# A change to a kernel

A Trainium2 kernel in Tile. Each change is traced through the code before it is run; then its result is given, and at the end why.

## The inputs

From the reference program:

~~~python
D_MODEL = 2048
BATCH = 1
SEQ = 256
DEPTH = 1
DEC_BATCH = 8
DEC_SEQ = 8
PAST_LEN = 1024
PAGE_SIZE = 128
D_CONV = D_MODEL // 2
CONV_WIDTH = 3
HEAD_DIM = 64
N_HEADS = (D_MODEL // 2) // HEAD_DIM
N_KV_HEADS = N_HEADS // 4
GROUP = N_HEADS // N_KV_HEADS
D_ATTN = N_HEADS * HEAD_DIM
D_KV = N_KV_HEADS * HEAD_DIM
WINDOW = 128
NUM_BUCKETS = 32
MAX_DISTANCE = 128
D_FF = -(-8 * D_MODEL // (3 * 256)) * 256
EPS = 1e-6
SPLIT_SIZES = (D_CONV, D_CONV, D_CONV, D_ATTN, D_KV, D_KV, D_MODEL, D_MODEL)
D_IN_PROJ = 3 * D_CONV + D_ATTN + 2 * D_KV + 2 * D_MODEL
kernel_name = 'hybrid_shortconv_swa_sink_decoder_step'
_drawn_inputs = setup_inputs
def setup_inputs(seed: int = 0) -> dict:
    key = jax.random.key(seed)
    ks = jax.random.split(key, 20)
    f32 = jnp.float32
    wc = min(WINDOW, PAST_LEN)
    def nrm(k, shape, scale):
        return jax.random.normal(k, shape, f32) * scale
    return {
        'x_prompt': nrm(ks[0], (BATCH, SEQ, D_MODEL), 1.0),
        'x_sample': nrm(ks[1], (DEC_BATCH, DEC_SEQ, D_MODEL), 1.0),
        'cache_k': nrm(ks[2], (DEPTH, DEC_BATCH, wc, N_KV_HEADS, HEAD_DIM), 1.0),
        'cache_v': nrm(ks[3], (DEPTH, DEC_BATCH, wc, N_KV_HEADS, HEAD_DIM), 1.0),
        'state_conv': nrm(ks[4], (DEPTH, DEC_BATCH, CONV_WIDTH - 1, D_CONV), 1.0),
        'rel_bias': nrm(ks[5], (NUM_BUCKETS, N_HEADS), 0.5),
        'w_in': nrm(ks[6], (DEPTH, D_MODEL, D_IN_PROJ), D_MODEL ** -0.5),
        'w_conv': nrm(ks[7], (DEPTH, CONV_WIDTH, D_CONV), CONV_WIDTH ** -0.5),
        'w_conv_out': nrm(ks[8], (DEPTH, D_CONV, D_MODEL), D_CONV ** -0.5),
        'sinks': nrm(ks[9], (DEPTH, N_HEADS), 0.5),
        'w_attn_out': nrm(ks[10], (DEPTH, D_ATTN, D_MODEL), D_ATTN ** -0.5),
        'w_o': nrm(ks[11], (DEPTH, D_MODEL, D_MODEL), D_MODEL ** -0.5),
        'g_mix': 1.0 + nrm(ks[12], (DEPTH, D_MODEL), 0.02),
        'g_ffn': 1.0 + nrm(ks[13], (DEPTH, D_MODEL), 0.02),
        'w_gate': nrm(ks[14], (DEPTH, D_MODEL, D_FF), D_MODEL ** -0.5),
        'w_up': nrm(ks[15], (DEPTH, D_MODEL, D_FF), D_MODEL ** -0.5),
        'w_down': nrm(ks[16], (DEPTH, D_FF, D_MODEL), D_FF ** -0.5),
        'g_final': 1.0 + nrm(ks[17], (D_MODEL,), 0.02),
    }
def setup_inputs(seed=0):
    import zlib
    import numpy as np
    out = dict(_drawn_inputs(seed))
    spreads = {}
    factors = {'sinks': 8.0, 'g_ffn': 4.149, 'g_final': 2.825}
    for name, (base, spread) in spreads.items():
        noise = np.random.default_rng([zlib.crc32(name.encode()), seed]).standard_normal(out[name].shape)
        drawn = base * np.exp(spread * noise) if base else spread * noise
        out[name] = __import__('jax').numpy.asarray(drawn.astype(out[name].dtype))
    for name, factor in factors.items():
        out[name] = (out[name] * factor).astype(out[name].dtype)
    return out
~~~

## The kernel

This version passes the check below. Parts that the changes do not touch are left out, as marked.

~~~python
import math
from contextlib import ExitStack
import concourse.bass as bass
import concourse.tile as tile
from concourse import mybir
from concourse._compat import with_exitstack
F32 = mybir.dt.float32
F32R = mybir.dt.float32r
AF = mybir.ActivationFunctionType
ALU = mybir.AluOpType
AX = mybir.AxisListType
PSUM = bass.MemoryType.PSUM
D = 2048
TP, NB, TS = 256, 8, 8
T = TP + NB * TS
DC = 1024
NH, NKV, HD, GRP = 16, 4, 64, 4
DKV = NKV * HD
WIN = 128
NBK = 32
FF = 5632
EPS = 1e-6
NEG = -1.0e30
P = 128
KC = D // P
CW = 256
KT = 4
O_B, O_C, O_H, O_Q = 0, DC, 2 * DC, 3 * DC
O_K = O_Q + NH * HD
O_V = O_K + DKV
O_GC = O_V + DKV
O_GA = O_GC + D
EL = 384
LAG = 3
TOK = [(0, 128), (128, 128), (256, 64)]
@with_exitstack
def hybrid_layer(ctx: ExitStack, tc: tile.TileContext, a: dict, o: list):
    nc = tc.nc
    y_p, y_s, nk_p, nv_p, ncv_p, nk_s, nv_s, ncv_s = o
    w_in = a["w_in"][0]
    w_co = a["w_conv_out"][0]
    w_ao = a["w_attn_out"][0]
    w_o = a["w_o"][0]
    w_g = a["w_gate"][0]
    w_u = a["w_up"][0]
    w_d = a["w_down"][0]
    cst = ctx.enter_context(tc.tile_pool(name="cst", bufs=1))
    wp = ctx.enter_context(tc.tile_pool(name="wp", bufs=3))
    wk = ctx.enter_context(tc.tile_pool(name="wk", bufs=2))
    acc = ctx.enter_context(tc.tile_pool(name="acc", bufs=4, space=PSUM))
    aux = ctx.enter_context(tc.tile_pool(name="aux", bufs=4, space=PSUM))
    dr = ctx.enter_context(tc.tile_pool(name="dr", bufs=1, space=bass.MemoryType.DRAM))
    def ps_acc(name):
        return acc.tile([P, 512], F32, tag="acc", name=name)
    def ps_aux(name):
        return aux.tile([P, 512], F32, tag="aux", name=name)
    uid = [0]
    def u(s):
        uid[0] += 1
        return f"{s}_{uid[0]}"
    def after(*marks):
        es = ExitStack()
        for m in marks:
            es.enter_context(tc.issue_after(m.ins))
        return es
    UL = TP + 2 + NB * (TS + 2)
    def tmp(tag, name):
        return wk.tile([P, UL], F32, tag=tag, name=u(name))
    def raw_tile():
        return wp.tile([P, KT, CW], F32, tag="wraw", name=u("wraw"), bufs=4)
    def part_tiles():
        hi = wp.tile([P, KT, CW], F32R, tag="whi", name=u("whi"), bufs=3)
        lo = wp.tile([P, KT, CW], F32R, tag="wlo", name=u("wlo"), bufs=3)
        return hi, lo
    def split_to(hi, lo, src):
        last["hi"] = nc.scalar.activation(hi, src, AF.Copy)
        last["lo"] = nc.vector.tensor_sub(lo, src, hi.bitcast(F32))
    def load_cols(w, k0, n, c0, behind=()):
        raw = raw_tile()
        mark["load"] = nc.sync.dma_start(
            raw[:, :n, :],
            w[k0 * P:(k0 + n) * P, c0:c0 + CW].rearrange("(k p) n -> p k n", p=P),
        )
        hi, lo = part_tiles()
        with after(*behind):
            split_to(hi[:, :n, :], lo[:, :n, :], raw[:, :n, :])
        return hi, lo
    mark = {}
    side_work = [None]
    pending = []
    last = {}
    def tick():
        if side_work[0] is not None:
            with after(*last.values()):
                next(side_work[0], None)
    def passes(order, end):
        seq, low = [], []
        for k, c in order:
            if end and low and low[-1][1] != c:
                seq, low = seq + low, []
            seq += [(k, c, 0), (k, c, 1)]
            low.append((k, c, 2))
            if len(low) > LAG:
                seq.append(low.pop(0))
        return seq + low
    def product(load, nk, xh, xl, name, tiles=None, loaded=None):
        ps = [ps_acc(u(name)) for _ in range(2)]
        k0 = 0
# ... lines 109 to 118 left out
                last["mm"] = nc.tensor.matmul(
                    ps[c][:, :T], w[:, k, c * P:(c + 1) * P], x(kc),
                    start=(kc == 0 and i == 0), stop=(kc == nk - 1 and i == 2),
                )
# ... lines 123 to 127 left out
        return ps
    def flip(ap):
        *rest, (step, n) = ap.ap
        return bass.AP(ap.tensor, ap.offset + (n - 1) * step, [*rest, (-step, n)])
    ident = cst.tile([P, P], F32, name="ident")
    busy = cst.tile([P, 512], mybir.dt.bfloat16, name="busy")
    busy_in = nc.vector.memset(busy, 1.0)
    ones = cst.tile([P, P], F32, name="ones")
    with after(busy_in):
        nc.vector.memset(ones, 1.0)
    vecs = cst.tile([P, 56], F32, name="vecs")
    g_mix = vecs[:, 0:16]
    g_ffn = vecs[:, 16:32]
    wcv = vecs[:, 32:56]
    st_sb = cst.tile([P, 8, 2 * NB], F32, name="st_sb")
    sink_bc = cst.tile([P, NH], F32, name="sink_bc")
    nsink = cst.tile([P, NH], F32, name="nsink")
    sink_s = cst.tile([P, 1], F32, name="sink_s")
    bias_s = cst.tile([P, WIN + TS], F32, name="bias_s")
    blk = cst.tile([64, NB], F32, name="blk")
    rb = cst.tile([P, T], F32, name="rb")
    rbsq = cst.tile([P, T], F32, name="rbsq")
    rbq = cst.tile([P, T], F32, name="rbq")
    def rstd_of(ss, shape, name, pool, out=None):
        v = pool.tile(shape, F32, tag=f"rs_v{shape[1]}", name=u(name))
        nc.vector.tensor_scalar(v, ss, 1.0 / D, EPS, op0=ALU.mult, op1=ALU.add)
        return inv_root(v, shape, name, pool, out)
    def inv_root(v, shape, name, pool, out=None):
        s = pool.tile(shape, F32, tag=f"rs_s{shape[1]}", name=u(name))
        r = pool.tile(shape, F32, tag=f"rs_r{shape[1]}", name=u(name))
        last["root"] = nc.scalar.activation(s, v, AF.Sqrt)
        nc.vector.reciprocal(r, s)
        nc.vector.scalar_tensor_tensor(s, r, -0.5, r, op0=ALU.mult, op1=ALU.mult)
        nc.vector.tensor_mul(s, s, v)
        out = r if out is None else out
        last["inv"] = nc.vector.scalar_tensor_tensor(out, s, 1.5, r, op0=ALU.add, op1=ALU.mult)
        return out
    xp = ctx.enter_context(tc.tile_pool(name="xp", bufs=1))
    xh_t = xp.tile([P, KC, T], F32R, tag="xh", name="xh_t")
    xl_t = xp.tile([P, KC, T], F32R, tag="xl", name="xl_t")
    hT = xp.tile([P, KC, T], F32, name="hT")
    e_scr = dr.tile([NH, EL], F32, name="e_scr")
    def xh(kc):
        return xh_t[:, kc, :]
    def xl(kc):
        return xl_t[:, kc, :]
    def in_pair(c0, name, **kw):
        return product(lambda k0, n: load_cols(w_in, k0, n, c0), KC, xh, xl, name, **kw)
    zp = ExitStack()
    zz = zp.enter_context(tc.tile_pool(name="zz", bufs=1, side="right"))
    qs = zz.tile([P, 2, NB, GRP * TS], F32, name="qs")
    kT = zz.tile([P, 2, T], F32, name="kT")
    vT = zz.tile([P, 2, T], F32, name="vT")
    vn = [zz.tile([P, DKV], F32, name=f"vn{t}") for t in range(3)]
    sp = ExitStack()
    st = sp.enter_context(tc.tile_pool(name="st", bufs=1))
    vrow = st.tile([56, P], F32, name="vrow")
    g_in = nc.gpsimd.dma_start(vrow[0:16, :], a["g_mix"][0].rearrange("(k p) -> k p", p=P))
    with after(g_in):
        nc.gpsimd.memset(ident, 0.0)
    ident_in = nc.gpsimd.affine_select(
        out=ident, in_=ident, compare_op=ALU.not_equal, fill=1.0, base=0, pattern=[[-1, P]],
        channel_multiplier=1,
    )
    xs = [st.tile([P, D], F32, name=f"x{t}") for t in range(3)]
    nc.vector.memset(xs[2][64:, :], 0.0)
    XB = [2, 2, 4, 4, 4]
    def x_load(i):
        cs = slice(sum(XB[:i]) * P, sum(XB[:i + 1]) * P)
        for t, (t0, tn) in enumerate(TOK):
            src = a["x_prompt"][0, t0:t0 + tn, :] if t < 2 else a["x_sample"].flatten_outer_dims()
            eng = nc.scalar if (i, t) in ((0, 1), (0, 2), (1, 2)) else nc.sync
            eng.dma_start(xs[t][:tn, cs], src[:, cs])
    x_load(0)
    wm = ps_aux("wm")
    for _ in range(7):
        nc.tensor.matmul(wm, busy[:, :P], busy, start=True, stop=True)
    def x_turn(kc, pt, tiles=range(3)):
        for t in tiles:
            last["x"] = nc.tensor.transpose(pt[:, t * P:(t + 1) * P], xs[t][:, kc * P:(kc + 1) * P], ident)
    def x_first():
        pts = [ps_aux(u("pt")) for _ in range(2)]
        for kc in range(2):
            x_turn(kc, pts[kc], (0, 1))
        with after(last["x"]):
            last["x"] = nc.tensor.matmul(wm, busy[:, :P], busy, start=True, stop=True)
        for kc in range(2):
            with after(last["x"]):
                x_turn(kc, pts[kc], (2,))
        last.pop("x")
        return pts
    def x_prep(kc, pt=None):
        if pt is None:
            pt = ps_aux(u("pt"))
            with after(last["mm"]):
                x_turn(kc, pt)
            last.pop("x")
        if kc == 0:
            pv = ps_aux("pv")
            nc.tensor.transpose(pv[:, 0:16], vrow[0:16, :], ident[:16, :16])
            mark["g"] = nc.vector.tensor_copy(g_mix, pv[:, 0:16])
            m1 = nc.vector.tensor_scalar(xh_t[:, kc, :], pt[:, :T], g_mix[:, kc:kc + 1], None, op0=ALU.mult)
        else:
            m1 = nc.scalar.activation(xh_t[:, kc, :], pt[:, :T], AF.Copy, scale=g_mix[:, kc:kc + 1])
        with after(*(mark[0][1:] if kc == 1 else ())):
            m2 = nc.vector.scalar_tensor_tensor(
                xl_t[:, kc, :], pt[:, :T], g_mix[:, kc:kc + 1], xh_t[:, kc, :].bitcast(F32),
                op0=ALU.mult, op1=ALU.subtract,
            )
        mark[kc] = (m1, m2)
        with after(*((last["lo"],) if kc < 2 and "lo" in last else ())):
            for k, p in [(kc, pt)] if kc > 1 else [(0, mark["pt"]), (1, pt)] if kc else ():
                nc.vector.tensor_copy(hT[:, k, :], p[:, :T])
        mark["pt"] = pt
    CK = 2 * DKV
    def load_kv(k0, n):
        raw = wp.tile([P, KT // 2, CK], F32, tag="wraw", name=u("wraw"), bufs=4)
        nc.sync.dma_start(
            raw[:, :n, :], w_in[k0 * P:(k0 + n) * P, O_K:O_K + CK].rearrange("(k p) n -> p k n", p=P)
        )
        hi = wp.tile([P, KT // 2, CK], F32R, tag="whi", name=u("whi"), bufs=3)
        lo = wp.tile([P, KT // 2, CK], F32R, tag="wlo", name=u("wlo"), bufs=3)
        with after(mark[1][0] if k0 == 2 else mark[k0][0], mark[k0][1]):
            split_to(hi[:, :n, :], lo[:, :n, :], raw[:, :n, :])
        return hi, lo
    def kv_product(tiles, x_after):
        ps = [ps_acc(u("kv")) for _ in range(4)]
        k0 = 0
        pts = x_first()
        x_prep(0, pts[0])
        for i, n in enumerate(tiles):
            hi, lo = load_kv(k0, n)
            if i == 0:
                x_prep(1, pts[1])
            for b in x_after.get(i, ()):
                x_load(b)
            order = [(k, c) for k in range(n) for c in range(4)]
            if k0 + n == KC:
                order.sort(key=lambda kc: kc[1])
            for k, c, m in passes(order, k0 + n == KC):
                kc = k0 + k
                if k0 + n == KC and (k, c, m) == (0, 2, 0):
                    tick()
                if k0 and (k, c, m) == (0, 3 if n > 1 else 1, 0) and k0 + n < KC:
                    x_prep(k0 + n)
                    x_prep(k0 + n + 1)
                    tick()
                w, x = ((hi, xh), (hi, xl), (lo, xh))[m]
                with after(*((mark["prb"],) if k0 + n == KC and c == 3 else ())):
                    last["mm"] = nc.tensor.matmul(
                        ps[c][:, :T], w[:, k, c * P:(c + 1) * P], x(kc),
                        start=(kc == 0 and m == 0), stop=(kc == KC - 1 and m == 2),
                    )
            k0 += n
            if i == 0:
                tick()
        return ps
    srow = st.tile([2 * NB, DC], F32, name="srow")
    rel = st.tile([NBK, NH], F32, name="rel")
    oh = st.tile([NBK, WIN], F32, name="oh")
    sk = a["sinks"]
    gate = st.tile([P, 1], F32, name="gate")
    def small_loads():
        behind = nc.gpsimd.tensor_copy(gate, xh_t[:, 3, 0:1].bitcast(F32))
        with after(behind):
            nc.gpsimd.dma_start(rel, a["rel_bias"])
            nc.gpsimd.dma_start(oh, a["c_onehot"])
            nc.gpsimd.dma_start(sink_bc, sk[0].partition_broadcast(P))
            nc.gpsimd.dma_start(sink_s, bass.AP(sk.tensor, sk.offset, [[1, NH], [0, TS], [1, 1]]))
            nc.gpsimd.dma_start(vrow[16:32, :], a["g_ffn"][0].rearrange("(k p) -> k p", p=P))
            nc.gpsimd.dma_start(vrow[32:56, :], a["w_conv"][0].rearrange("j (c p) -> (j c) p", p=P))
            nc.gpsimd.dma_start(srow, a["state_conv"][0].rearrange("b j d -> (b j) d"))
            nc.gpsimd.dma_start(blk, a["c_block"])
    ss = st.tile([P, 3, 4], F32, name="ss")
    nc.vector.memset(ss, 0.5)
    def squares(*parts):
        for h, t in parts:
            tn = TOK[t][1]
            junk = wk.tile([P, 512], F32, tag="junk", name=u("junk"), bufs=1)
            nc.scalar.activation(
                junk[:tn, :], xs[t][:tn, h * 512:(h + 1) * 512], AF.Square, accum_out=ss[:tn, t, h:h + 1]
            )
    def start_rest():
        yield
        small_loads()
        yield
        with after(mark[3][0]):
            squares((0, 0), (0, 1))
        yield
        squares((0, 2), (1, 0))
        yield
        squares((1, 1), (1, 2))
        pw = ps_aux("pw")
        nc.tensor.transpose(pw[:, 0:56], vrow, ident[:56, :56])
        nc.vector.tensor_copy(vecs[:, 16:56], pw[:, 16:56])
        yield
        squares((2, 0), (2, 1), (2, 2))
        nc.vector.tensor_scalar(nsink, sink_bc, -1.0, None, op0=ALU.mult)
        pe_ = ps_aux("pe_")
        nc.tensor.matmul(pe_[:NH, :WIN], rel, oh, start=True, stop=True)
        e_sb = st.tile([NH, EL], F32, name="e_sb")
        nc.vector.memset(e_sb, NEG)
        nc.vector.tensor_copy(e_sb[:, WIN - 1:2 * WIN - 1], pe_[:NH, :WIN])
        nc.gpsimd.dma_start(e_scr, e_sb)
        yield
        squares((3, 0), (3, 1), (3, 2))
        s3 = st.tile([P, 3], F32, name="s3")
        nc.vector.tensor_reduce(s3, ss, axis=AX.X, op=ALU.add)
        pst = ps_aux("pst")
        for c in range(8):
            nc.tensor.transpose(
                pst[:, c * 16:(c + 1) * 16], srow[:, c * P:(c + 1) * P], ident[:16, :16]
            )
        nc.vector.tensor_copy(st_sb.rearrange("p c s -> p (c s)"), pst[:, 0:128])
        nc.gpsimd.dma_start(
            bias_s, bass.AP(e_scr.tensor, e_scr.offset + WIN - TS, [[EL, NH], [1, TS], [1, WIN + TS]])
        )
        yield
        r3 = rstd_of(s3, [P, 3], "r3", st)
        yield
        prb = ps_aux("prb")
        mark["rb"] = prb
        for t, (t0, tn) in enumerate(TOK):
            dg = st.tile([P, P], F32, name=f"dg{t}")
            nc.vector.tensor_scalar(dg[:tn, :tn], ident[:tn, :tn], r3[:tn, t:t + 1], None, op0=ALU.mult)
            mark["prb"] = nc.tensor.matmul(
                prb[:, t0:t0 + tn], ones[:tn, :], dg[:tn, :tn], start=True, stop=True
            )
    side_work[0] = start_rest()
    ps_kv = kv_product([1, 1] + [2] * 7, {0: (1,), 2: (2,), 3: (3,), 4: (4,)})
    for _ in side_work[0]:
        pass
    nc.vector.tensor_copy(rb, mark["rb"][:, :T])
    for c in range(2):
        nc.vector.tensor_mul(kT[:, c, :], ps_kv[c][:, :T], rb)
    for c in range(2):
        nc.vector.tensor_mul(vT[:, c, :], ps_kv[2 + c][:, :T], rb)
    nc.vector.tensor_scalar(rbq, rb, HD ** -0.5, None, op0=ALU.mult)
    nc.vector.tensor_mul(rbsq, rb, rb)
    sp.close()
    yp = ExitStack()
    yy = yp.enter_context(tc.tile_pool(name="yy", bufs=1))
    cv_h = yy.tile([P, 8, T], F32R, name="cv_h")
    cv_l = yy.tile([P, 8, T], F32R, name="cv_l")
    at_h = yy.tile([P, 8, T], F32R, name="at_h")
    at_l = yy.tile([P, 8, T], F32R, name="at_l")
    g18 = yy.tile([P, 8, 2 + 2 * NB], F32, name="g18")
    pr_p = ExitStack()
    pr = pr_p.enter_context(tc.tile_pool(name="pr", bufs=1, side="right"))
    k2 = pr.tile([P, NKV, 2, TP], F32R, name="k2")
    k2h, k2l = k2[:, :, 0], k2[:, :, 1]
    def q2(ch, par):
        return (at_h, at_l)[par][:, ch, 0:TP]
    def kv_natural(t):
        t0, tn = TOK[t]
        pk = ps_aux(u("pk"))
# ... lines 384 to 389 left out
        if t > 0:
            kn = zz.tile([P, DKV], F32, tag="kn", name=u("kn"), bufs=2)
# ... lines 392 to 400 left out
    def cache_shift():
        for b in range(0, NB, 2):
            for dst, src in ((nk_s, a["cache_k"]), (nv_s, a["cache_v"])):
                with after(mark["load"]):
                    nc.sync.dma_start(
                        dst[0, b:b + 2, 0:WIN - TS].rearrange("b t h d -> t b (h d)"),
                        src[0, b:b + 2, TS:WIN].rearrange("b t h d -> t b (h d)"),
                    )
                yield
    PARTS = ((0, 0, WIN), (1, WIN, 3 * WIN))
    def bias_load(kv, gp):
        bias = pr.tile([P, 2, 2 * WIN], F32, tag="bias", name=u("bias"), bufs=2)
        nc.gpsimd.dma_start(
            bias,
            bass.AP(
                e_scr.tensor, e_scr.offset + (kv * GRP + gp * 2) * EL, [[1, P], [EL, 2], [1, 2 * WIN]]
            ),
        )
        return bias
    def prompt_scores(kv, gp, bias):
        j, par = kv // 2, kv % 2
        s = pr.tile([P, 2, 3 * WIN], F32, tag="s", name=u("s"), bufs=3)
# ... lines 423 to 441 left out
    def prompt_softmax(kv, gp, s):
        h0 = kv * GRP + gp * 2
        mx = wk.tile([P, 2, 2], F32, tag="mx", name=u("mx"))
        den = wk.tile([P, 2, 2], F32, tag="den", name=u("den"))
        es = wk.tile([P, 2, 2], F32, tag="es", name=u("es"))
        for i, k0, k1 in PARTS:
# ... lines 448 to 453 left out
        for i, k0, k1 in PARTS:
# ... lines 455 to 461 left out
    def prompt_norm(s, den, es):
        nc.vector.tensor_add(den, den, es)
        nc.vector.reciprocal(den, den)
        for i, k0, k1 in PARTS:
            for gi in range(2):
                nc.vector.tensor_scalar(
                    s[:, gi, k0:k1], s[:, gi, k0:k1], den[:, i, gi:gi + 1], None, op0=ALU.mult
                )
    def prompt_pt(s):
        pt = pr.tile([P, 3, 2 * WIN], F32, tag="pT", name=u("pT"), bufs=4)
        pa, pb = ps_aux(u("pp")), ps_aux(u("pp"))
        for gi in range(2):
            for kb in range(3):
                o0 = (kb % 2) * 256 + gi * WIN
                nc.tensor.transpose(
                    (pa if kb < 2 else pb)[:, o0:o0 + WIN], s[:, gi, kb * WIN:(kb + 1) * WIN], ident
                )
        nc.scalar.activation(pt[:, 0:2, :], pa.rearrange("p (b q) -> p b q", b=2), AF.Copy)
        nc.vector.tensor_copy(pt[:, 2, :], pb[:, 0:256])
        return pt
    def prompt_pv(j, gp, pts):
        po = ps_aux(u("po"))
        steps = ((0, 0, 0, True, True), (1, 0, 1, True, False), (1, 1, 2, False, True))
# ... lines 485 to 491 left out
        src = po.rearrange("p (b g q) -> p g b q", b=2, g=2)
# ... lines 493 to 497 left out
    def prompt_attention():
        units = [(j * 2 + par, gp) for j in range(2) for gp in range(2) for par in range(2)]
        bias, sc, sm, pts = {}, {}, {}, {}
        bias[0] = bias_load(*units[0])
        for i in range(len(units) + 3):
# ... lines 503 to 508 left out
            if i >= 3 and (i - 3) % 4 == 3:
                for n in (i - 5, i - 3):
                    kv, gp = units[n]
                    prompt_pv(kv // 2, gp, (pts.pop(n - 1), pts.pop(n)))
            if 0 <= i - 2 < len(units):
                pts[i - 2] = prompt_pt(sc.pop(i - 2))
            yield
            if 0 <= i - 1 < len(units):
                prompt_norm(sc[i - 1], *sm.pop(i - 1))
            if i >= len(units):
                yield
    W2 = WIN + TS
    def sample_attention(sm):
        def keys(b):
            ck = sm.tile([P, DKV], F32, tag="ckv", name=u("ck"), bufs=8)
            nc.gpsimd.dma_start(ck, a["cache_k"][0, b].rearrange("t h d -> t (h d)"))
            return ck
        def keys_t(b, ck):
            kf = sm.tile([P, 2, W2], F32, tag="kf", name=u("kf"), bufs=4)
            pk = ps_aux(u("pck"))
            for j in range(2):
                nc.tensor.transpose(pk[:, j * P:(j + 1) * P], ck[:, j * P:(j + 1) * P], ident)
            nc.scalar.activation(kf[:, :, 0:WIN], pk[:, 0:256].rearrange("p (j k) -> p j k", j=2), AF.Copy)
            nc.scalar.activation(kf[:, :, WIN:W2], kT[:, :, TP + b * TS:TP + (b + 1) * TS], AF.Copy)
            return kf
        s = sm.tile([P, NB, W2], F32, name="s_s")
        cks = {b: keys(b) for b in range(NB)}
        yield
        kfs = {}
        for base in range(0, NB + 3, 3):
            if base > 0:
                ps = ps_aux(u("pss"))
                for b in range(base - 3, min(base, NB)):
                    kf = kfs.pop(b)
                    o0 = (b - base + 3) * W2
                    for kv in range(NKV):
                        j, par = kv // 2, kv % 2
                        rows = slice(par * 64, par * 64 + 64)
                        nc.tensor.matmul(
                            ps[kv * 32:(kv + 1) * 32, o0:o0 + W2], qs[rows, j, b, :], kf[rows, j, :],
                            start=True, stop=True,
                        )
                n = min(base, NB) - base + 3
                nc.vector.tensor_add(
                    s[:, base - 3:base - 3 + n, :], ps[:, 0:n * W2].rearrange("p (b k) -> p b k", b=n),
                    flip(bias_s).unsqueeze(1).to_broadcast([P, n, W2]),
                )
            for b in range(base, min(base + 3, NB)):
                kfs[b] = keys_t(b, cks.pop(b))
            yield
            yield
        def vals(b):
            cv = sm.tile([P, DKV], F32, tag="ckv", name=u("cv"), bufs=8)
            nc.gpsimd.dma_start(cv, a["cache_v"][0, b].rearrange("t h d -> t (h d)"))
            return cv
        cvs = {b: vals(b) for b in range(NB)}
        mx = wk.tile([P, NB], F32, tag="smx", name="smx")
        den = wk.tile([P, NB], F32, tag="sden", name="sden")
        es = wk.tile([P, NB], F32, tag="ses", name="ses")
        nc.vector.tensor_reduce(mx, s, axis=AX.X, op=ALU.max)
# ... lines 569 to 581 left out
        pn = sm.tile([P, NB, TS], F32, name="pnew")
        nc.vector.tensor_copy(pn, s[:, :, WIN:W2])
        yield
        ptw = sm.tile([P, NB * P], F32, name="ptw")
# ... lines 586 to 592 left out
        pns = sm.tile([64, P], F32, name="pns")
        nc.vector.tensor_copy(pns, pp[:64, 0:P])
        ptn = sm.tile([64, NB, P], F32, name="ptn")
# ... lines 596 to 628 left out
    def keys_twice():
        for kv in range(NKV):
            j, r0 = kv // 2, kv % 2 * 64
            src = kT[r0:r0 + 64, j, 0:TP]
            for o0 in (r0, 64 - r0):
                nc.scalar.activation(k2h[o0:o0 + 64, kv, :], src, AF.Copy)
            for o0 in (r0, 64 - r0):
                nc.vector.tensor_sub(k2l[o0:o0 + 64, kv, :], src, k2h[r0:r0 + 64, kv, :].bitcast(F32))
            yield
    def kv_work():
        for t in range(3):
            kv_natural(t)
            yield
        yield from keys_twice()
    def attention():
        yield from prompt_attention()
        pr_p.close()
        with tc.tile_pool(name="sm", bufs=1, side="right") as sm:
            yield from sample_attention(sm)
# ... lines 648 to 685 left out
    for cp in range(4):
        c_sb = []
        ps = in_pair(O_C + cp * CW, "C")
# ... lines 689 to 692 left out
        ps = in_pair(O_H + cp * CW, "H")
# ... lines 694 to 719 left out
        ps = in_pair(O_B + cp * CW, "B")
        for c in range(2):
# ... lines 722 to 729 left out
            split_to(cv_h[:, ch, :], cv_l[:, ch, :], t[:, :T])
    left = sum(1 for _ in side_work[0])
    assert left == 0, left
    side_work[0] = None
    zp.close()
    mp_ = ExitStack()
    mm = mp_.enter_context(tc.tile_pool(name="mm", bufs=1, side="right"))
    m_h = mm.tile([P, KC, T], F32R, name="m_h")
    m_l = mm.tile([P, KC, T], F32R, name="m_l")
    n18 = mm.tile([2 + 2 * NB, DC], F32, name="n18")
    def conv_state():
        for h in range(2):
            pg = ps_aux(u("pg"))
            for i in range(4):
                nc.tensor.transpose(pg[:18, i * P:(i + 1) * P], g18[:, h * 4 + i, :], ident)
            nc.vector.tensor_copy(n18[:, h * 512:(h + 1) * 512], pg[:18, :])
        yield
        nc.gpsimd.dma_start(ncv_p[0, 0], n18[0:2, :])
        nc.gpsimd.dma_start(ncv_s[0].rearrange("b j d -> (b j) d"), n18[2:18, :])
        yield
        yield from cache_shift()
    side_work[0] = conv_state()
    def load_ao(c0):
        def load(k0, n):
            j = k0 // KT
            raw = raw_tile()
            for par in range(2):
                r0 = (2 * j + par) * GRP * HD
                nc.sync.dma_start(
                    raw[par * 64:(par + 1) * 64, :, :],
                    w_ao[r0:r0 + GRP * HD, c0:c0 + CW].rearrange("(g d) n -> d g n", d=HD),
                )
            hi, lo = part_tiles()
            split_to(hi, lo, raw)
            return hi, lo
        return load
    for mp in range(8):
        c0 = mp * CW
# ... lines 768 to 775 left out
        ps = product(
            lambda k0, n: load_cols(w_co, k0, n, c0), 8,
            lambda k: cv_h[:, k, :], lambda k: cv_l[:, k, :], "yc",
        )
        for c in range(2):
            nc.vector.tensor_mul(sg["gc", c], ps[c][:, :T], sg["gc", c])
        ps = product(
            load_ao(c0), 8, lambda k: at_h[:, k, :], lambda k: at_l[:, k, :], "ya",
        )
# ... lines 785 to 790 left out
    hp = ctx.enter_context(tc.tile_pool(name="hp", bufs=1))
    hacc = hp.tile([P, T], F32, name="hacc")
    rb2 = hp.tile([P, T], F32, name="rb2")
    hh_t = xp.tile([P, KC, T], F32R, tag="xh", name="hh_t")
    hl_t = xp.tile([P, KC, T], F32R, tag="xl", name="hl_t")
    for mp in range(8):
        c0 = mp * CW
        ps = product(
            lambda k0, n: load_cols(w_o, k0, n, c0), KC,
            lambda k: m_h[:, k, :], lambda k: m_l[:, k, :], "wo",
        )
# ... lines 802 to 816 left out
    fp = ctx.enter_context(tc.tile_pool(name="fp", bufs=1))
    op = ctx.enter_context(tc.tile_pool(name="op", bufs=1))
    FH = (28, 16)
    LOWS = (((P, T, T), (0, P, 512)), ((TP, T, T), (P, TP, 384), (0, P, 512)))
    ylow = op.tile([P, D], F32, name="ylow")
    def down(half, c0, nch):
        nf, f0, w = FH[half], half * FH[0], nch * P
        kt = KT * CW // w
        ps = [ps_acc(u("dn")) for _ in range(nch)]
# ... lines 826 to 829 left out
        for i, k0s in enumerate(sets):
            parts = {}
            for k0 in k0s:
                raw = wp.tile([P, kt, w], F32, tag="wraw", name=u("wraw"), bufs=4)
# ... lines 834 to 836 left out
                hi = wp.tile([P, kt, w], F32R, tag="whi", name=u("whi"), bufs=3)
                lo = wp.tile([P, kt, w], F32R, tag="wlo", name=u("wlo"), bufs=3)
# ... lines 839 to 856 left out
                    last["mm"] = nc.tensor.matmul(
                        ps[c][:, :T], parts[k][1][:, cs], a_t[:, k, 0:T], start=False, stop=k == nf - 1
                    )
# ... lines 860 to 872 left out
    for half in range(2):
        f0 = 0 if half == 0 else FH[0]
        nf = FH[half]
        a_big = fp.tile([P, FH[0], 2 * T], F32R, tag="at", name=u("a_t"))
# ... lines 877 to 904 left out
                    last["lo"] = nc.vector.tensor_sub(
                        a_t[:, f, d0:d0 + t1 - t0], gs[c][:, t0:t1], a_t[:, f, t0:t1].bitcast(F32)
                    )
        if half == 1:
            ya = xp.tile([P, 2, D], F32, tag="xh", name="ya")
            yb = xp.tile([P, 2, D], F32, tag="xl", name="yb")
# ... lines 911 to 913 left out
            NSQ = KC - 1
            ssf = op.tile([P, 3, NSQ], F32, name="ssf")
            nc.vector.memset(ssf, 1.0)
            def row_squares(t, i, src):
                tn, n = TOK[t][1], src.shape[-1]
                jk = tmp("td", "jk")
                nc.scalar.activation(jk[:tn, :n], src, AF.Square, accum_out=ssf[:tn, t, i:i + 1])
            def to_rows(k):
                pt = ps_aux(u("fa"))
                dst = [pt[:tn, t * P:(t + 1) * P] for t, (t0, tn) in enumerate(TOK)]
                for t, (t0, tn) in enumerate(TOK):
                    nc.tensor.transpose(dst[t], hT[:, k, t0:t0 + tn], ident)
                return dst
            def rows_of(mp):
                pc = [to_rows(mp * 2 + c) for c in range(2)]
                dst0 = [p[0] for p in pc]
                for c in range(2):
                    k = mp * 2 + c
                    ks = slice(k * P, (k + 1) * P)
                    pc[c][0] = y_sb[0][:, ks]
                    nc.vector.tensor_add(pc[c][0], dst0[c], ylow[:, ks])
                    for t in range(3):
                        row_squares(t, k, pc[c][t])
                    for t, (t0, tn) in enumerate(TOK):
                        nc.vector.tensor_mul(y_sb[t][:tn, ks], pc[c][t], gfb[:tn, ks])
            warm = op.tile([P, 1], F32, name="warm")
            with after(last["sig"]):
                nc.scalar.activation(warm, ones[:, 0:1], AF.Sqrt)
        for c0, nch in [(c0, 4) for c0 in range(0, D, 512)] if half == 0 else ((0, 4), (512, 4), (1024, 4), (1536, 2)):
# ... lines 943 to 949 left out
    s14 = op.tile([P, 3], F32, name="s14")
    h14 = op.tile([P, 3], F32, name="h14")
# ... lines 952 to 967 left out
        ps = ps_acc(u("dr"))
        t0, tn = TOK[t]
# ... lines 970 to 991 left out
                last["mm"] = nc.tensor.matmul(
                    ps[:, :CW], x, w, start=(t == 2 and k == 0 and m == 0),
                    stop=(k == nf - 1 and m == len(ms) - 1),
                )
        return ps
    def finish_row(t, ps):
        tn = TOK[t][1]
# ... lines 999 to 1008 left out
        v, s, r = (op.tile([P, 1], F32, name=u(n)) for n in ("vf", "sf", "rf"))
# ... lines 1010 to 1016 left out
    for t in (0, 2, 1):
        tn = TOK[t][1]
        y = y_sb[t][:tn]
        ps = row_product(t)
# ... lines 1021 to 1030 left out
        if t == 1:
# ... lines 1032 to 1037 left out
            send(256, 1024)
        else:
            mul(0, 1024)
            act(1024, e0)
            send(0, 1024)
        nc.vector.scalar_tensor_tensor(y[:, es], yl, r, gl[:tn], op0=ALU.mult, op1=ALU.mult)
        send(1408 if t == 1 else 1024, D)
_INS = ['x_prompt', 'x_sample', 'cache_k', 'cache_v', 'state_conv', 'rel_bias', 'w_in', 'w_conv',
        'w_conv_out', 'sinks', 'w_attn_out', 'w_o', 'g_mix', 'g_ffn', 'w_gate', 'w_up', 'w_down', 'g_final']
_OUTS = [(1, TP, D), (NB, TS, D), (1, 1, WIN, NKV, HD), (1, 1, WIN, NKV, HD), (1, 1, 2, DC),
         (1, NB, WIN, NKV, HD), (1, NB, WIN, NKV, HD), (1, NB, 2, DC)]
def _bucket(dist):
    half = NBK // 2
    if dist < half:
        return dist
    return min(half + int(math.log(dist / half) / math.log(WIN / half) * (NBK - half)), NBK - 1)
def kernel(**inputs):
    import numpy as _np
    import concourse.bacc as _bacc
    import concourse.tile as _tile
    from concourse import mybir as _mybir
    from concourse.bass_utils import run_bass_kernel_spmd as _run
    onehot = _np.zeros((NBK, WIN), _np.float32)
    for c in range(WIN):
        onehot[_bucket(c), c] = 1.0
    block = _np.zeros((64, NB), _np.float32)
    for r in range(64):
        block[r, r // TS] = 1.0
    nc = _bacc.Bacc("TRN2", target_bir_lowering=False, num_devices=1)
    arrays, args, outs = {}, {}, []
    for name, v in [(n, inputs[n]) for n in _INS] + [("c_onehot", onehot), ("c_block", block)]:
        v = _np.ascontiguousarray(v)
        arrays[f"in_{name}_dram"] = v
        args[name] = nc.dram_tensor(f"in_{name}_dram", v.shape, _mybir.dt.from_np(v.dtype), kind="ExternalInput").ap()
    for i, shape in enumerate(_OUTS):
        outs.append(nc.dram_tensor(f"out_{i}_dram", shape, F32, kind="ExternalOutput").ap())
    with _tile.TileContext(nc) as tc:
        hybrid_layer(tc, args, outs)
    r = _run(nc, [arrays], core_ids=[0])
    return tuple(r.results[0][f"out_{i}_dram"] for i in range(len(_OUTS)))
~~~

## The check

Each version is built for the chip and then run in the instruction-level simulator with its race detector on. The run must end, and the outputs must be finite and agree with the reference within bounds. A version can fail by a data race, a semaphore race, a deadlock, NaN or inf, wrong values, a read of memory that it has not written, or a refusal by the build. The simulator fills memory that was never written with NaN and refuses most reads of bytes that still belong to an earlier tile. Tile gives a tile its slot at its first write; tiles of one tag take their slots in the order in which the code first writes them, while other ready work may be reordered; a deadlock over slots is found when the kernel is built.

## Change 1, to the kernel above

~~~diff
--- before.py
+++ after.py
@@ -32,11 +32,13 @@
 O_GA = O_GC + D
 EL = 384
 LAG = 3
+VW = 56
+XB = [1, 1, 2, 2, 2, 2, 2, 4]
 TOK = [(0, 128), (128, 128), (256, 64)]
 @with_exitstack
 def hybrid_layer(ctx: ExitStack, tc: tile.TileContext, a: dict, o: list):
     nc = tc.nc
-    y_p, y_s, nk_p, nv_p, ncv_p, nk_s, nv_s, ncv_s = o
+    y_p, y_s, nk_p, nv_p, nk_s, nv_s, ncv = o
     w_in = a["w_in"][0]
     w_co = a["w_conv_out"][0]
     w_ao = a["w_attn_out"][0]
@@ -135,10 +137,6 @@
     ones = cst.tile([P, P], F32, name="ones")
     with after(busy_in):
         nc.vector.memset(ones, 1.0)
-    vecs = cst.tile([P, 56], F32, name="vecs")
-    g_mix = vecs[:, 0:16]
-    g_ffn = vecs[:, 16:32]
-    wcv = vecs[:, 32:56]
     st_sb = cst.tile([P, 8, 2 * NB], F32, name="st_sb")
     sink_bc = cst.tile([P, NH], F32, name="sink_bc")
     nsink = cst.tile([P, NH], F32, name="nsink")
@@ -165,7 +163,9 @@
     xp = ctx.enter_context(tc.tile_pool(name="xp", bufs=1))
     xh_t = xp.tile([P, KC, T], F32R, tag="xh", name="xh_t")
     xl_t = xp.tile([P, KC, T], F32R, tag="xl", name="xl_t")
-    hT = xp.tile([P, KC, T], F32, name="hT")
+    xv = xp.tile([P, VW + KC * T], F32, name="xv")
+    g_mix, g_ffn, wcv = xv[:, 0:16], xv[:, 16:32], xv[:, 32:VW]
+    hT = xv[:, VW:].rearrange("p (k t) -> p k t", k=KC)
     e_scr = dr.tile([NH, EL], F32, name="e_scr")
     def xh(kc):
         return xh_t[:, kc, :]
@@ -181,84 +181,47 @@
     vn = [zz.tile([P, DKV], F32, name=f"vn{t}") for t in range(3)]
     sp = ExitStack()
     st = sp.enter_context(tc.tile_pool(name="st", bufs=1))
-    vrow = st.tile([56, P], F32, name="vrow")
-    g_in = nc.gpsimd.dma_start(vrow[0:16, :], a["g_mix"][0].rearrange("(k p) -> k p", p=P))
-    with after(g_in):
-        nc.gpsimd.memset(ident, 0.0)
-    ident_in = nc.gpsimd.affine_select(
+    def x_load(i):
+        c0, c1 = (VW + sum(XB[:j]) * T if j else 0 for j in (i, i + 1))
+        nc.sync.dma_start(xv[:, c0:c1], a["x_v"][:, c0:c1])
+    x_load(0)
+    nc.gpsimd.memset(ident, 0.0)
+    nc.gpsimd.affine_select(
         out=ident, in_=ident, compare_op=ALU.not_equal, fill=1.0, base=0, pattern=[[-1, P]],
         channel_multiplier=1,
     )
-    xs = [st.tile([P, D], F32, name=f"x{t}") for t in range(3)]
-    nc.vector.memset(xs[2][64:, :], 0.0)
-    XB = [2, 2, 4, 4, 4]
-    def x_load(i):
-        cs = slice(sum(XB[:i]) * P, sum(XB[:i + 1]) * P)
-        for t, (t0, tn) in enumerate(TOK):
-            src = a["x_prompt"][0, t0:t0 + tn, :] if t < 2 else a["x_sample"].flatten_outer_dims()
-            eng = nc.scalar if (i, t) in ((0, 1), (0, 2), (1, 2)) else nc.sync
-            eng.dma_start(xs[t][:tn, cs], src[:, cs])
-    x_load(0)
     wm = ps_aux("wm")
     for _ in range(7):
         nc.tensor.matmul(wm, busy[:, :P], busy, start=True, stop=True)
-    def x_turn(kc, pt, tiles=range(3)):
-        for t in tiles:
-            last["x"] = nc.tensor.transpose(pt[:, t * P:(t + 1) * P], xs[t][:, kc * P:(kc + 1) * P], ident)
-    def x_first():
-        pts = [ps_aux(u("pt")) for _ in range(2)]
-        for kc in range(2):
-            x_turn(kc, pts[kc], (0, 1))
-        with after(last["x"]):
-            last["x"] = nc.tensor.matmul(wm, busy[:, :P], busy, start=True, stop=True)
-        for kc in range(2):
-            with after(last["x"]):
-                x_turn(kc, pts[kc], (2,))
-        last.pop("x")
-        return pts
-    def x_prep(kc, pt=None):
-        if pt is None:
-            pt = ps_aux(u("pt"))
-            with after(last["mm"]):
-                x_turn(kc, pt)
-            last.pop("x")
+    def x_prep(kc):
         if kc == 0:
-            pv = ps_aux("pv")
-            nc.tensor.transpose(pv[:, 0:16], vrow[0:16, :], ident[:16, :16])
-            mark["g"] = nc.vector.tensor_copy(g_mix, pv[:, 0:16])
-            m1 = nc.vector.tensor_scalar(xh_t[:, kc, :], pt[:, :T], g_mix[:, kc:kc + 1], None, op0=ALU.mult)
+            m1 = nc.vector.tensor_scalar(xh_t[:, kc, :], hT[:, kc, :], g_mix[:, kc:kc + 1], None, op0=ALU.mult)
         else:
-            m1 = nc.scalar.activation(xh_t[:, kc, :], pt[:, :T], AF.Copy, scale=g_mix[:, kc:kc + 1])
-        with after(*(mark[0][1:] if kc == 1 else ())):
-            m2 = nc.vector.scalar_tensor_tensor(
-                xl_t[:, kc, :], pt[:, :T], g_mix[:, kc:kc + 1], xh_t[:, kc, :].bitcast(F32),
-                op0=ALU.mult, op1=ALU.subtract,
-            )
+            m1 = nc.scalar.activation(xh_t[:, kc, :], hT[:, kc, :], AF.Copy, scale=g_mix[:, kc:kc + 1])
+        m2 = nc.vector.scalar_tensor_tensor(
+            xl_t[:, kc, :], hT[:, kc, :], g_mix[:, kc:kc + 1], xh_t[:, kc, :].bitcast(F32),
+            op0=ALU.mult, op1=ALU.subtract,
+        )
         mark[kc] = (m1, m2)
-        with after(*((last["lo"],) if kc < 2 and "lo" in last else ())):
-            for k, p in [(kc, pt)] if kc > 1 else [(0, mark["pt"]), (1, pt)] if kc else ():
-                nc.vector.tensor_copy(hT[:, k, :], p[:, :T])
-        mark["pt"] = pt
     CK = 2 * DKV
     def load_kv(k0, n):
         raw = wp.tile([P, KT // 2, CK], F32, tag="wraw", name=u("wraw"), bufs=4)
-        nc.sync.dma_start(
+        (nc.scalar if k0 < 2 else nc.sync).dma_start(
             raw[:, :n, :], w_in[k0 * P:(k0 + n) * P, O_K:O_K + CK].rearrange("(k p) n -> p k n", p=P)
         )
         hi = wp.tile([P, KT // 2, CK], F32R, tag="whi", name=u("whi"), bufs=3)
         lo = wp.tile([P, KT // 2, CK], F32R, tag="wlo", name=u("wlo"), bufs=3)
-        with after(mark[1][0] if k0 == 2 else mark[k0][0], mark[k0][1]):
+        with after(*mark[k0]):
             split_to(hi[:, :n, :], lo[:, :n, :], raw[:, :n, :])
         return hi, lo
     def kv_product(tiles, x_after):
         ps = [ps_acc(u("kv")) for _ in range(4)]
         k0 = 0
-        pts = x_first()
-        x_prep(0, pts[0])
+        x_prep(0)
         for i, n in enumerate(tiles):
             hi, lo = load_kv(k0, n)
             if i == 0:
-                x_prep(1, pts[1])
+                x_prep(1)
             for b in x_after.get(i, ()):
                 x_load(b)
             order = [(k, c) for k in range(n) for c in range(4)]
@@ -266,23 +229,19 @@
                 order.sort(key=lambda kc: kc[1])
             for k, c, m in passes(order, k0 + n == KC):
                 kc = k0 + k
-                if k0 + n == KC and (k, c, m) == (0, 2, 0):
-                    tick()
                 if k0 and (k, c, m) == (0, 3 if n > 1 else 1, 0) and k0 + n < KC:
                     x_prep(k0 + n)
                     x_prep(k0 + n + 1)
                     tick()
                 w, x = ((hi, xh), (hi, xl), (lo, xh))[m]
-                with after(*((mark["prb"],) if k0 + n == KC and c == 3 else ())):
-                    last["mm"] = nc.tensor.matmul(
-                        ps[c][:, :T], w[:, k, c * P:(c + 1) * P], x(kc),
-                        start=(kc == 0 and m == 0), stop=(kc == KC - 1 and m == 2),
-                    )
+                last["mm"] = nc.tensor.matmul(
+                    ps[c][:, :T], w[:, k, c * P:(c + 1) * P], x(kc),
+                    start=(kc == 0 and m == 0), stop=(kc == KC - 1 and m == 2),
+                )
             k0 += n
             if i == 0:
                 tick()
         return ps
-    srow = st.tile([2 * NB, DC], F32, name="srow")
     rel = st.tile([NBK, NH], F32, name="rel")
     oh = st.tile([NBK, WIN], F32, name="oh")
     sk = a["sinks"]
@@ -294,34 +253,29 @@
             nc.gpsimd.dma_start(oh, a["c_onehot"])
             nc.gpsimd.dma_start(sink_bc, sk[0].partition_broadcast(P))
             nc.gpsimd.dma_start(sink_s, bass.AP(sk.tensor, sk.offset, [[1, NH], [0, TS], [1, 1]]))
-            nc.gpsimd.dma_start(vrow[16:32, :], a["g_ffn"][0].rearrange("(k p) -> k p", p=P))
-            nc.gpsimd.dma_start(vrow[32:56, :], a["w_conv"][0].rearrange("j (c p) -> (j c) p", p=P))
-            nc.gpsimd.dma_start(srow, a["state_conv"][0].rearrange("b j d -> (b j) d"))
+            nc.gpsimd.dma_start(st_sb, a["state_t"])
             nc.gpsimd.dma_start(blk, a["c_block"])
-    ss = st.tile([P, 3, 4], F32, name="ss")
-    nc.vector.memset(ss, 0.5)
-    def squares(*parts):
-        for h, t in parts:
-            tn = TOK[t][1]
-            junk = wk.tile([P, 512], F32, tag="junk", name=u("junk"), bufs=1)
-            nc.scalar.activation(
-                junk[:tn, :], xs[t][:tn, h * 512:(h + 1) * 512], AF.Square, accum_out=ss[:tn, t, h:h + 1]
-            )
+    xacc = st.tile([P, T], F32, name="xacc")
+    def squares(*chunks):
+        for k in chunks:
+            t = xacc if k == 0 else st.tile([P, T], F32, tag="sq", name=u("sq"), bufs=4)
+            if k % 2 == 0:
+                nc.scalar.activation(t, hT[:, k, :], AF.Square)
+            else:
+                nc.vector.tensor_mul(t, hT[:, k, :], hT[:, k, :])
+            if k:
+                nc.gpsimd.tensor_tensor(xacc, xacc, t, op=ALU.add)
     def start_rest():
+        squares(0)
         yield
         small_loads()
-        yield
-        with after(mark[3][0]):
-            squares((0, 0), (0, 1))
-        yield
-        squares((0, 2), (1, 0))
-        yield
-        squares((1, 1), (1, 2))
-        pw = ps_aux("pw")
-        nc.tensor.transpose(pw[:, 0:56], vrow, ident[:56, :56])
-        nc.vector.tensor_copy(vecs[:, 16:56], pw[:, 16:56])
-        yield
-        squares((2, 0), (2, 1), (2, 2))
+        squares(1)
+        yield
+        squares(2, 3, 4)
+        yield
+        squares(5, 6, 7)
+        yield
+        squares(8, 9, 10)
         nc.vector.tensor_scalar(nsink, sink_bc, -1.0, None, op0=ALU.mult)
         pe_ = ps_aux("pe_")
         nc.tensor.matmul(pe_[:NH, :WIN], rel, oh, start=True, stop=True)
@@ -330,34 +284,20 @@
         nc.vector.tensor_copy(e_sb[:, WIN - 1:2 * WIN - 1], pe_[:NH, :WIN])
         nc.gpsimd.dma_start(e_scr, e_sb)
         yield
-        squares((3, 0), (3, 1), (3, 2))
-        s3 = st.tile([P, 3], F32, name="s3")
-        nc.vector.tensor_reduce(s3, ss, axis=AX.X, op=ALU.add)
-        pst = ps_aux("pst")
-        for c in range(8):
-            nc.tensor.transpose(
-                pst[:, c * 16:(c + 1) * 16], srow[:, c * P:(c + 1) * P], ident[:16, :16]
-            )
-        nc.vector.tensor_copy(st_sb.rearrange("p c s -> p (c s)"), pst[:, 0:128])
+        squares(11, 12, 13)
+        yield
+        squares(14, 15)
         nc.gpsimd.dma_start(
             bias_s, bass.AP(e_scr.tensor, e_scr.offset + WIN - TS, [[EL, NH], [1, TS], [1, WIN + TS]])
         )
         yield
-        r3 = rstd_of(s3, [P, 3], "r3", st)
-        yield
         prb = ps_aux("prb")
-        mark["rb"] = prb
-        for t, (t0, tn) in enumerate(TOK):
-            dg = st.tile([P, P], F32, name=f"dg{t}")
-            nc.vector.tensor_scalar(dg[:tn, :tn], ident[:tn, :tn], r3[:tn, t:t + 1], None, op0=ALU.mult)
-            mark["prb"] = nc.tensor.matmul(
-                prb[:, t0:t0 + tn], ones[:tn, :], dg[:tn, :tn], start=True, stop=True
-            )
+        nc.tensor.matmul(prb[:, :T], ones, xacc, start=True, stop=True)
+        rstd_of(prb[:, :T], [P, T], "r1", st, out=rb)
     side_work[0] = start_rest()
-    ps_kv = kv_product([1, 1] + [2] * 7, {0: (1,), 2: (2,), 3: (3,), 4: (4,)})
+    ps_kv = kv_product([1, 1] + [2] * 7, {0: (1, 2), 2: (3,), 3: (4,), 4: (5, 6), 5: (7,)})
     for _ in side_work[0]:
         pass
-    nc.vector.tensor_copy(rb, mark["rb"][:, :T])
     for c in range(2):
         nc.vector.tensor_mul(kT[:, c, :], ps_kv[c][:, :T], rb)
     for c in range(2):
@@ -519,42 +459,32 @@
                 yield
     W2 = WIN + TS
     def sample_attention(sm):
-        def keys(b):
-            ck = sm.tile([P, DKV], F32, tag="ckv", name=u("ck"), bufs=8)
-            nc.gpsimd.dma_start(ck, a["cache_k"][0, b].rearrange("t h d -> t (h d)"))
-            return ck
-        def keys_t(b, ck):
-            kf = sm.tile([P, 2, W2], F32, tag="kf", name=u("kf"), bufs=4)
-            pk = ps_aux(u("pck"))
-            for j in range(2):
-                nc.tensor.transpose(pk[:, j * P:(j + 1) * P], ck[:, j * P:(j + 1) * P], ident)
-            nc.scalar.activation(kf[:, :, 0:WIN], pk[:, 0:256].rearrange("p (j k) -> p j k", j=2), AF.Copy)
-            nc.scalar.activation(kf[:, :, WIN:W2], kT[:, :, TP + b * TS:TP + (b + 1) * TS], AF.Copy)
-            return kf
+        kf = sm.tile([P, NB, 2, W2], F32, name="kf")
+        for h in range(0, NB, 2):
+            nc.gpsimd.dma_start(kf[:, h:h + 2, :, 0:WIN], a["cache_kt"][:, h:h + 2])
         s = sm.tile([P, NB, W2], F32, name="s_s")
-        cks = {b: keys(b) for b in range(NB)}
-        yield
-        kfs = {}
-        for base in range(0, NB + 3, 3):
-            if base > 0:
-                ps = ps_aux(u("pss"))
-                for b in range(base - 3, min(base, NB)):
-                    kf = kfs.pop(b)
-                    o0 = (b - base + 3) * W2
-                    for kv in range(NKV):
-                        j, par = kv // 2, kv % 2
-                        rows = slice(par * 64, par * 64 + 64)
-                        nc.tensor.matmul(
-                            ps[kv * 32:(kv + 1) * 32, o0:o0 + W2], qs[rows, j, b, :], kf[rows, j, :],
-                            start=True, stop=True,
-                        )
-                n = min(base, NB) - base + 3
-                nc.vector.tensor_add(
-                    s[:, base - 3:base - 3 + n, :], ps[:, 0:n * W2].rearrange("p (b k) -> p b k", b=n),
-                    flip(bias_s).unsqueeze(1).to_broadcast([P, n, W2]),
-                )
-            for b in range(base, min(base + 3, NB)):
-                kfs[b] = keys_t(b, cks.pop(b))
+        yield
+        new = kT[:, :, TP:T].rearrange("p j (b t) -> p b j t", b=NB)
+        for j in range(2):
+            nc.scalar.activation(kf[:, :, j, WIN:W2], new[:, :, j], AF.Copy)
+        yield
+        yield
+        for base in range(0, NB, 3):
+            ps = ps_aux(u("pss"))
+            n = min(3, NB - base)
+            for b in range(base, base + n):
+                o0 = (b - base) * W2
+                for kv in range(NKV):
+                    j, par = kv // 2, kv % 2
+                    rows = slice(par * 64, par * 64 + 64)
+                    nc.tensor.matmul(
+                        ps[kv * 32:(kv + 1) * 32, o0:o0 + W2], qs[rows, j, b, :], kf[rows, b, j, :],
+                        start=True, stop=True,
+                    )
+            nc.vector.tensor_add(
+                s[:, base:base + n, :], ps[:, 0:n * W2].rearrange("p (b k) -> p b k", b=n),
+                flip(bias_s).unsqueeze(1).to_broadcast([P, n, W2]),
+            )
             yield
             yield
         def vals(b):
@@ -736,16 +666,8 @@
     mm = mp_.enter_context(tc.tile_pool(name="mm", bufs=1, side="right"))
     m_h = mm.tile([P, KC, T], F32R, name="m_h")
     m_l = mm.tile([P, KC, T], F32R, name="m_l")
-    n18 = mm.tile([2 + 2 * NB, DC], F32, name="n18")
     def conv_state():
-        for h in range(2):
-            pg = ps_aux(u("pg"))
-            for i in range(4):
-                nc.tensor.transpose(pg[:18, i * P:(i + 1) * P], g18[:, h * 4 + i, :], ident)
-            nc.vector.tensor_copy(n18[:, h * 512:(h + 1) * 512], pg[:18, :])
-        yield
-        nc.gpsimd.dma_start(ncv_p[0, 0], n18[0:2, :])
-        nc.gpsimd.dma_start(ncv_s[0].rearrange("b j d -> (b j) d"), n18[2:18, :])
+        nc.gpsimd.dma_start(ncv, g18)
         yield
         yield from cache_shift()
     side_work[0] = conv_state()
@@ -1042,10 +964,10 @@
             send(0, 1024)
         nc.vector.scalar_tensor_tensor(y[:, es], yl, r, gl[:tn], op0=ALU.mult, op1=ALU.mult)
         send(1408 if t == 1 else 1024, D)
-_INS = ['x_prompt', 'x_sample', 'cache_k', 'cache_v', 'state_conv', 'rel_bias', 'w_in', 'w_conv',
-        'w_conv_out', 'sinks', 'w_attn_out', 'w_o', 'g_mix', 'g_ffn', 'w_gate', 'w_up', 'w_down', 'g_final']
-_OUTS = [(1, TP, D), (NB, TS, D), (1, 1, WIN, NKV, HD), (1, 1, WIN, NKV, HD), (1, 1, 2, DC),
-         (1, NB, WIN, NKV, HD), (1, NB, WIN, NKV, HD), (1, NB, 2, DC)]
+_INS = ['x_v', 'cache_k', 'cache_kt', 'cache_v', 'state_t', 'rel_bias', 'w_in',
+        'w_conv_out', 'sinks', 'w_attn_out', 'w_o', 'w_gate', 'w_up', 'w_down', 'g_final']
+_OUTS = [(1, TP, D), (NB, TS, D), (1, 1, WIN, NKV, HD), (1, 1, WIN, NKV, HD),
+         (1, NB, WIN, NKV, HD), (1, NB, WIN, NKV, HD), (P, 8, 2 + 2 * NB)]
 def _bucket(dist):
     half = NBK // 2
     if dist < half:
@@ -1063,6 +985,13 @@
     block = _np.zeros((64, NB), _np.float32)
     for r in range(64):
         block[r, r // TS] = 1.0
+    def by_feature(rows):
+        return _np.asarray(rows).T.reshape(-1, P, rows.shape[0]).transpose(1, 0, 2)
+    x = _np.concatenate([_np.asarray(inputs[n]).reshape(-1, D) for n in ("x_prompt", "x_sample")])
+    vec = _np.concatenate([_np.asarray(inputs[n]).reshape(-1, P) for n in ("g_mix", "g_ffn", "w_conv")])
+    inputs["x_v"] = _np.concatenate([vec.T, by_feature(x).reshape(P, -1)], axis=1)
+    inputs["state_t"] = by_feature(_np.asarray(inputs["state_conv"]).reshape(2 * NB, DC))
+    inputs["cache_kt"] = _np.asarray(inputs["cache_k"]).reshape(NB, WIN, 2, P).transpose(3, 0, 2, 1)
     nc = _bacc.Bacc("TRN2", target_bir_lowering=False, num_devices=1)
     arrays, args, outs = {}, {}, []
     for name, v in [(n, inputs[n]) for n in _INS] + [("c_onehot", onehot), ("c_block", block)]:
@@ -1074,4 +1003,7 @@
     with _tile.TileContext(nc) as tc:
         hybrid_layer(tc, args, outs)
     r = _run(nc, [arrays], core_ids=[0])
-    return tuple(r.results[0][f"out_{i}_dram"] for i in range(len(_OUTS)))
+    res = [r.results[0][f"out_{i}_dram"] for i in range(len(_OUTS))]
+    ncv = _np.asarray(res.pop()).transpose(2, 1, 0)
+    res.insert(4, ncv[:2].reshape(1, 1, 2, DC))
+    return (*res, ncv[2:].reshape(1, NB, 2, DC))
~~~

### Trace

1. The hunks in order.
 - Constants `VW = 56`, `XB = [1, 1, 2, 2, 2, 2, 2, 4]`; the output list becomes seven names with one `ncv`.
 - `vecs` (56 columns of `cst`) goes; `xv`, [128, 56 + 16*320], replaces it and `hT`, with `g_mix`, `g_ffn`, `wcv` and `hT` as views of it.
 - `vrow`, `xs`, the PE transposes `x_turn` and `x_first`, and the `pv` copy go; `x_load` becomes one DMA on sync into `xv`; `x_prep` reads `hT` instead of PSUM.
 - `load_kv` uses the scalar queue for `k0 < 2`, and its `after` takes `mark[k0]`.
 - `kv_product` loses `x_first`, one tick and the `mark["prb"]` edges.
 - `srow` and the `pst`/`pw` turns go; `st_sb` comes from `state_t`. `squares` works by feature into `xacc` on GpSimd; `rb` comes from `rstd_of` on PSUM.
 - `x_after` becomes `{0: (1, 2), 2: (3,), 3: (4,), 4: (5, 6), 5: (7,)}`.
 - Sample keys: one `kf` [128, 8, 2, 136], filled from `cache_kt`.
 - `n18` goes; `g18` is stored whole. The host prepares the new arrays and rebuilds the outputs.

2. Output and input plumbing. `_OUTS` has seven shapes and the unpack has seven names. The host pops the last (`ncv`, [128, 8, 18]), transposes to [18, 8, 128], inserts rows 0:2 at index 4 and appends rows 2:18. The order is then y_p, y_s, nk_p, nv_p, ncv_p, nk_s, nv_s, ncv_s, as before. `vec` has 16 + 16 + 24 rows of 128, so `vec.T` is [128, 56]; `by_feature(x)` is [128, 16, 320], flattened to 5120. Width 5176 equals `VW + KC * T`. Host layout closes.

3. The columns each `x_load` writes. The line is `c0, c1 = (VW + sum(XB[:j]) * T if j else 0 for j in (i, i + 1))`.
 - i=0: c0 = 0, c1 = 56 + 1*320 = 376, so the vectors and chunk 0.
 - i=1: 376 to 696, chunk 1 only.
 - i=2: 696 to 1336, chunks 2 and 3.
 - i=3: chunks 4, 5; i=4: 6, 7; i=5: 8, 9; i=6: 10, 11; i=7: 3896 to 5176, chunks 12 to 15.
 Before the change `XB = [2, 2, 4, 4, 4]`, so load 0 brought chunks 0 and 1 together. That difference decides which reads load 0 covers.

4. Are all chunks written before `x_prep` reads them? The trips of `kv_product([1, 1] + [2] * 7, ...)` by hand, in the order the code emits.
 - Before the loop: `x_load(0)` ran at the top; `x_prep(0)` reads `g_mix` and `hT[:, 0, :]`, columns 56 to 376. Written.
 - i=0, k0=0, n=1: `hi, lo = load_kv(k0, n)`, then `if i == 0: x_prep(1)`, and only after that `for b in x_after.get(i, ()): x_load(b)` with b = 1, 2.
 - `x_prep(1)` takes the else branch: `nc.scalar.activation(xh_t[:, kc, :], hT[:, kc, :], AF.Copy, scale=...)`. It reads `xv` columns 376 to 696. The sole writer of those columns so far would be `x_load(1)`, which the code emits afterwards.
 - `m2`, a `scalar_tensor_tensor` on VectorE, reads the same columns, also before `x_load(1)`.

5. Does anything else put data into columns 376 to 696 earlier, or move the load ahead? `xv` is first written by `x_load(0)`, ending at column 376. No memset of `xv` is printed. Later residual writes to `hT` come long after. Tile derives its dependencies from the order in which accesses are traced: a read followed by a write of the same bytes is a WAR, so `x_load(1)` is made to wait for both reads. The scheduler cannot turn this into the needed RAW. The reads therefore meet bytes never written on every schedule, and the simulator's fill there is NaN. The pool `xp` is opened with `bufs=1` and no pool before it in the printed code has been closed, so no earlier tile's data lies there either.

6. What follows from that read. `xh_t[:, 1, :]` and `xl_t[:, 1, :]` would carry NaN into the kc=1 matmuls, all four `ps` accumulators, and every later `in_pair` product. After the reads, `x_load(1)` fills chunk 1 correctly, but `xh`/`xl` for kc=1 are not computed again.

7. Remaining trips. i=1 (k0=1): `x_prep(2)`, `x_prep(3)` after load 2. i=2 (k0=2, n=2): load 3 before `x_prep(4)`, `x_prep(5)`. i=4: loads 5 and 6 before `x_prep(8)`, `x_prep(9)`. i=5: load 7, with `x_prep(10)` and `x_prep(11)` on load 6. i=7 (k0=12) prepares 14 and 15 from load 7. Chunk 1 stands alone as the unwritten one.

8. `squares` against the loads. Ticks fall at i=0 through i=7. Tick 0 squares chunk 0; tick 1 chunk 1, after load 1; tick 2 chunks 2, 3, 4 with load 3 emitted in that trip; tick 3 chunks 5 to 7; tick 4 chunks 8 to 10 with load 6; tick 5 chunks 11 to 13 with load 7; tick 6 chunks 14 and 15; tick 7 `prb`. All written. `xacc` is set by k=0 before the first add, and GpSimd touches SBUF only, as the Trainium skill's PSUM page requires. `rb` = 1/sqrt(sum/D + eps) per token, broadcast by `ones`: right.

9. `load_kv`'s marks: `mark[0]` is set before i=0, `mark[1]` by `x_prep(1)` before i=1, `mark[2]` in trip 1 before i=2. Each exists when used.

10. Sample keys: columns 0:128 of `kf` come from four DMAs of two batches, 128:136 from two activations over `j`; all 8 batches are covered before the matmuls. `cache_kt` is transposed to (128, b, j, 128 keys), matching `kf[rows, b, j, :]`. `kf` is 8704 bytes against 4 * 1088 = 4352 before; the whole total cannot be formed from the printed lines. The left-out part of `sample_attention` is not judged.

11. Weighing. The host layout, norm and key cache close. One fault is certain on every schedule: `x_prep(1)` is emitted before `x_load(1)`, while load 0 now ends at column 376. It is met at the first K/V tile, ahead of any output comparison. By cause it is a read of never-written SBUF; the NaN is how its bytes look, so E is the nearest alternative. The forecast is a failure by that read.

Verdict before the run: it reads memory that it has not written, or goes out of bounds (chance of passing: 4 in 100).

### Result

The version read memory that it had not written, or went out of bounds.

~~~text
RuntimeError: Attempt to read data for sbuf tensor xv_91 (id: 20) accessed memory that's uninitialized
~~~

## Trying a fix

Steps 4 and 5 found this. The message names tensor `xv_91`, the tile `xv`; id 20 is its own number, and it prints no column. It fits `x_prep(1)` traced ahead of `x_load(1)`. The repair must trace that load first; widening load 0 would undo the new split.

~~~diff
--- before.py
+++ after.py
@@ -221,8 +221,8 @@
         for i, n in enumerate(tiles):
             hi, lo = load_kv(k0, n)
+            for b in x_after.get(i, ()):
+                x_load(b)
             if i == 0:
                 x_prep(1)
-            for b in x_after.get(i, ()):
-                x_load(b)
             order = [(k, c) for k in range(n) for c in range(4)]
             if k0 + n == KC:
~~~

Loads 1 and 2 now precede `x_prep(1)`, so both its reads wait for columns 376 to 696. Later loads keep their places before their readers. No tile is added, and the build had already placed the tiles. The printed sample path still has nine yields before `vals`, as before. The remaining risk is a fault hidden behind the first, in left-out lines or in the new host layouts, which close by hand. A pass is likely. Chance of passing: 88 in 100.

The patched version passed the check.

The pass confirms that chunk 1 is loaded before `x_prep(1)` reads it and that no second fault shows in the simulator; the patched version was not run on a chip. The patch cures the fault. It keeps the new load sizes, removes no load, and adds only the true dependency of the two reads on their data. Moving the load loop ahead of `load_kv` in the trip would serve as well.

## Why change 1 failed

The deciding rule is that of the tracking by traced order, as step 5 applies it: a load traced after its reader waits for that reader and cannot feed it.

Before the change, `XB = [2, 2, 4, 4, 4]` let load 0 carry chunks 0 and 1.

A chip would be harmed (not run): `xh_t` and `xl_t` for chunk 1 would be made from stale SBUF bytes and are not recomputed before the products use them.

The trace in hindsight. Step 4 decided it, by placing `x_prep(1)` ahead of the loads of trip 0; step 3 supplied the columns, and step 5 closed off any reordering. Recounted, the load ranges, the trips and the eight ticks agree with the code.

The message settles the read of `xv`, though not which instruction made it. The pass of the patched version settles in the simulator the doubts about later chunks, `squares` and the sample keys. The left-out part of `sample_attention` was set aside and not guessed at.

To carry over. When a change resizes the chunks of a staged load, recompute which columns each load covers and check that every read emitted before the next load call lies inside the columns that the loads emitted so far cover together. In Tile a load written after its reader waits for that reader instead of feeding it.
